# A change to a kernel

A Trainium2 kernel in raw Bass. Each change is traced through the code before it is run; then its result is given, and at the end why.

## The inputs

From the reference program:

~~~python
D_MODEL = 2048
BATCH = 1
SEQ = 256
DEPTH = 1
D_MIX = D_MODEL
D_FOURIER = D_MIX // 2
N_FOURIER_GROUPS = 4
FOURIER_GROUP = D_FOURIER // N_FOURIER_GROUPS
D_MLSTM = D_MIX - D_FOURIER
N_MLSTM_HEADS = 4
HEAD_V = D_MLSTM // N_MLSTM_HEADS
HEAD_QK = HEAD_V // 2
D_QK = N_MLSTM_HEADS * HEAD_QK
N_GATES = 4 * N_MLSTM_HEADS
D_IN = D_FOURIER + 2 * D_QK + 2 * D_MLSTM + N_GATES
CHUNK = 64
D_FF = 5632
CONV_W = 3
N_MOD = 6
EPS = 1e-6
M_INIT = -1e30
SSM_WIDTH = 1024
SSM_GROUP = 16
SSM_GROUPS = SSM_WIDTH // SSM_GROUP
SSM_STATE = 64
DT_MIN = 1e-3
DT_MAX = 1e-1
N_HEADS = 16
N_KV = 4
HEADS_PER_KV = N_HEADS // N_KV
HEAD_DIM = 64
CMP_LEN = 32
CMP_STRIDE = 16
CMP_HID = 256
SEL_BLOCK = 64
N_SEL = 16
WINDOW = 512
Q_BLOCK = 128
SEL_FORCE = 1e4
NEG_INF = -1e30
N_BUCKETS = 32
MAX_DIST = 1024
Q_COLS = N_HEADS * HEAD_DIM
KV_COLS = N_KV * HEAD_DIM
NSA_GATE_COLS = 3 * N_HEADS
IN_COLS = SSM_WIDTH + Q_COLS + 6 * KV_COLS + NSA_GATE_COLS + 2 * D_MODEL
def setup_inputs(seed=0):
    out = dict(first_inputs(seed))
    for name, value in second_inputs(seed + 1).items():
        if name != "x":
            out[name + "_2"] = value
    return out
def setup_inputs(seed=0):
    import zlib
    import numpy as np
    out = dict(_drawn_inputs(seed))
    spreads = {}
    factors = {'norm1_w': 6.776,
     'mlstm_norm_w': 8.0,
     'norm2_w': 7.417,
     'b_conv': 7.484,
     'ssm_a_re_2': 200.0,
     'cmp_pos_2': 6.415,
     'ffn2_post_g_2': 3.473,
     'ssm_a_im_2': 31.44,
     'ssm_log_dt_2': 33.72,
     'ssm_b_re_2': 43.624,
     'ssm_b_im_2': 43.52,
     'ssm_c_re_2': 43.784,
     'ssm_c_im_2': 43.64}
    for name, (base, spread) in spreads.items():
        noise = np.random.default_rng([zlib.crc32(name.encode()), seed]).standard_normal(out[name].shape)
        drawn = base * np.exp(spread * noise) if base else spread * noise
        out[name] = jnp.asarray(drawn.astype(out[name].dtype))
    for name, factor in factors.items():
        out[name] = (out[name] * factor).astype(out[name].dtype)
    return out
~~~

## The kernel

This version passes the check below. Parts that the changes do not touch are left out, as marked.

~~~python
import math
from contextlib import ExitStack
import numpy as np
import concourse.bass as bass
from concourse import mybir
F32 = mybir.dt.float32
F32R = mybir.dt.float32r
ACT = mybir.ActivationFunctionType
ALU = mybir.AluOpType
AX = mybir.AxisListType
ds = bass.ds
P = 128
T = 256
MT = T // P
D = 2048
KC = D // P
# ... lines 17 to 20 left out
UNIT = 2048
SLOTS = 4
HALF = 1024
ADA = 32
# ... lines 25 to 27 left out
GB_IN2 = GA_IN2 + D
# ... lines 29 to 31 left out
ST = 32
TWO_PI = 2 * math.pi
ROUND = 1.5 * 2.0 ** 23
class Steps:
    def __init__(self, eng, sem):
        self.eng, self.sem, self.n = eng, sem, 0
    def then(self, ins):
        self.n += 1
# ... lines 40 to 46 stand in the diff
            order.append((f"down{n}{part}", chunks, True))
    ffn(0)
    ffn(1)
    order += [("in2", 28, True), ("cmp", 4, False), ("merge", 64, True),
              ("out2", 16, True)]
    ffn(2)
    plan, unit, split, direct = {"ada": (0, 0, 0, ADA)}, ADA, 0, 0
# ... lines 54 to 60 stand in the diff
    ctx = ExitStack()
    def sem(name):
        return ctx.enter_context(nc.semaphore(name))
    base = 16512
    here = [base]
    def sb(name, cols, dt=F32, at=None, parts=P):
        at = here[0] if at is None else at
        t = nc.alloc_sbuf_tensor_at(name, [parts, cols], dt, offset=at)
        here[0] = max(here[0], at + (4 * cols + 31) // 32 * 32)
        return t
    stage = sb("stage", SLOTS * UNIT)
    w_hi = sb("w_hi", 2 * UNIT, F32R)
    w_lo = sb("w_lo", 2 * UNIT, F32R)
    xt_hi = sb("xt_hi", KC * T, F32R)
    xt_lo = sb("xt_lo", KC * T, F32R)
    XN = here[0]
    x_nat = sb("x_nat", MT * D)
# ... lines 78 to 81 left out
    f_nat = sb("f_nat", MT * D)
    RB = here[0]
    row = sb("row", D)
# ... lines 85 to 87 left out
    scale_cols = sb("scale_cols", 2 * KC)
    csilu = sb("csilu", KC)
# ... lines 90 to 112 left out
    wg_raw = sb("wg_raw", KC * 48)
    wg_hi = sb("wg_hi", KC * 48, F32R, at=FN)
    wg_lo = sb("wg_lo", KC * 48, F32R, at=FN + 3072)
    g_nat = sb("g_nat", MT * 48)
    ecols = sb("ecols", 32)
    dcols = sb("dcols", 64)
    SEL = here[0]
    sel1 = sb("sel1", 4 * P, parts=4)
    ones1 = sb("ones1", T, parts=4)
# ... lines 122 to 128 stand in the diff
    rowtab = sb("rowtab", 6 * P, at=TT)
    pt2 = sb("pt2", 28 * T, at=OV)
    swp = sb("swp", 4 * T, at=OV + 28672)
    v_nat = sb("v_nat", 4 * T, at=OV + 32768)
    o_nat = sb("o_nat", MT * 1024, at=OV + 36864)
    raw_k = sb("raw_k", 16 * 60, at=OV + 36864)
    raw_v = sb("raw_v", 16 * 60, at=OV + 40960)
    soft = sb("soft", 2 * 384, at=OV + 45056)
# ... lines 137 to 163 left out
    cc = sb("cc", 2 * 8 * P, at=base + 2 * UNIT * 4)
# ... lines 165 to 171 left out
    WR = base + SLOTS * UNIT * 4
# ... lines 173 to 179 left out
    backs = [sb("back_even", 4 * 512, at=WR + 24576), sb("back_odd", 4 * 512, at=base + 3 * UNIT * 4)]
    assert here[0] <= nc.sbuf_usable_end, (here[0], nc.sbuf_usable_end)
    ps = ctx.enter_context(nc.psum_tensor("ps", [P, 8 * 512], F32))
    gates_dram = nc.dram_tensor("gates_scratch", [2, D], F32).ap()
    rev_dram = nc.dram_tensor("rev_scratch", [16, P, 384], F32).ap()
    landed = [sem(f"landed{s}") for s in range(SLOTS)]
    late_in = [sem(f"late_in{s}") for s in range(4)]
    hi_made = sem("hi_made")
    split_made = sem("split_made")
    split_used = sem("split_used")
# ... lines 190 to 193 left out
    names = """const_in tab_in tab_ready tab_turned cols_made c_in c_turned csilu_made mod_made x_in
        ada_acc late_acc mod_turned norm_ssq norm_var norm_std norm_xhat norm_rs piece_made norm_turned norm_scaled norm_hi norm_done
        tile_copied rows_taken wg_in wg_split_hi wg_split g_rows g_rows_copied g_made g_copied
# ... lines 197 to 209 left out
    S = {n: sem(n) for n in names}
# ... lines 211 to 217 left out
    def bank(b, a=0, n=512, parts=P):
        return ps[0:parts, b * 512 + a:b * 512 + a + n]
    def chunk(t, k, m=None):
        return t[:, k * T:(k + 1) * T] if m is None else t[:, k * T + m * P:k * T + (m + 1) * P]
    def slot(s):
        return stage[:, s * UNIT:(s + 1) * UNIT]
# ... lines 224 to 235 left out
    def _(sp):
        def load(name, body_units, n_iter, fetch):
            first, split, direct, _ = plan[name]
            is_direct = name == "cmp"
            used, before = (direct_used, direct) if is_direct else (split_made, split)
            def body(i, fresh):
                for u in range(body_units):
                    moves = fetch(i, u)
                    if name == "ada":
                        if u >= SLOTS or not fresh:
# ... lines 246 to 251 stand in the diff
                        sp.wait_ge(S["bt_made"], 8)
                    if name == "merge" and fresh and u == 3:
                        sp.wait_ge(S["y_made"], 16)
                    for dst, src in moves:
                        sp.dma_start(dst, src).then_inc(landed[u % SLOTS], 16)
# ... lines 257 to 263 stand in the diff
                start = 0
            if n_iter - start == 1:
                body(start, False)
            elif n_iter > start:
                with sp.Fori(start, n_iter) as i:
                    body(i, False)
        def tiles(w, off=0):
            view = w.rearrange("(k p) n -> p k n", p=P)
            return lambda i, u: [(slot(u % SLOTS).rearrange("p (k n) -> p k n", n=P),
                                  view[:, :, ds(i * 4 * P + (off + u * P), P)])]
        def rows(w, r0, per_half, off=0):
            view = w[r0:r0 + 2 * P * per_half, :].rearrange("(c k p) n -> c p k n", p=P, k=2)
            return lambda i, u: [(slot(u % SLOTS).rearrange("p (k n) -> p k n", k=2),
                                  view[u % per_half][:, :, ds(i * HALF + (off + u // per_half * HALF), HALF)])]
        def pairs(ws, offs, f0):
            views = [w.rearrange("(k p) n -> p k n", p=P) for w in ws]
            return lambda i, u: [(slot(u % SLOTS).rearrange("p (k n) -> p k n", n=P),
                                  views[u % 2][:, :, ds(i * 2 * P + (offs[u % 2] + (f0 + u // 2) * P), P)])]
        def load_ffn(n):
            f = ffn_w[n]
            for part, (f0, chunks) in enumerate(PARTS):
                load(f"up{n}{part}", 4, chunks // 2, pairs(f["up"], f["off"], f0))
                per_half = chunks // 2
                if per_half % SLOTS == 0:
                    load(f"down{n}{part}", per_half, 2, rows(f["down"], f0 * P, per_half))
                else:
                    load(f"down{n}{part}", 2 * per_half, 1, rows(f["down"], f0 * P, per_half))
        ada = I["w_ada"].rearrange("(k p) n -> k p n", p=P)
# ... lines 292 to 297 stand in the diff
        load("in2", 4, 7, tiles(I["w_in_2"]))
        def fetch_cmp(i, u):
            w = I["cmp_k_w1_2"] if u < 2 else I["cmp_v_w1_2"]
            view = w.rearrange("(h k p) n -> h p k n", p=P, k=8)
            return [(slot(u).rearrange("p (k n) -> p k n", n=256), view[u % 2])]
        load("cmp", 4, 1, fetch_cmp)
        in2 = I["w_in_2"].rearrange("(k p) n -> p k n", p=P)
        halves = [I[n].rearrange("(k p) n -> p k n", p=P) for n in ("ssm_glu_w1_2", "ssm_glu_w2_2", "nsa_w_o_2")]
        def fetch_merge(i, u):
            to = slot(u).rearrange("p (k n) -> p k n", n=P)
# ... lines 308 to 313 left out
        load("merge", 4, 16, fetch_merge)
        load("out2", 8, 2, rows(I["w_out_2"], 0, 8))
        load_ffn(2)
        sp.wait_ge(S["x_made"], 6)
        sp.dma_start(out.rearrange("b (m p) d -> p (b m) d", p=P),
                     x_nat[:, :].rearrange("p (m d) -> p m d", m=MT)).then_inc(S["out_done"], 16)
        sp.wait_ge(S["out_done"], 16)
    @block.gpsimd
    def _(pool):
# ... lines 323 to 343 left out
        for dst, src in loads:
            pool.dma_start(dst, src).then_inc(S["tab_in"], 16)
# ... lines 346 to 355 left out
        for dst, src in ((dft1, "k_dft1"), (dft2, "k_dft2")):
            pool.dma_start(dst[:, :].rearrange("p (k n) -> p k n", n=512),
                           I[src].rearrange("(k p) n -> p k n", p=P)).then_inc(S["dft_in"], 16)
        ada = I["w_ada"].rearrange("(k p) n -> k p n", p=P)
        def late_source(n):
            at = 2 * D + n // 32 * D + n % 2 * HALF
            return ada[n % 32 // 2][:, at:at + HALF]
        for n in (2, 3, 0, 1, *range(4, 64)):
            if n >= 4:
                pool.wait_ge(S["late_acc"], n - 3)
            elif n < 2:
                pool.wait_ge(S["norm_turned"], 8)
            pool.dma_start(late_ring[n % 4][:, :], late_source(n)).then_inc(late_in[n % 4], 16)
        pool.wait_ge(S["mod_made"], 3)
        pool.dma_start(gates_dram[0].rearrange("(k p) -> p k", p=P), mod[:, 32:48]).then_inc(S["gate_out"], 16)
        pool.wait_ge(S["gate_out"], 16)
        rows_in = [0]
        def spread_row(src, at=0):
            if rows_in[0]:
                pool.wait_ge(S["row_used"], rows_in[0])
            rows_in[0] += 1
            pool.dma_start(row[:, at:D], src.partition_broadcast(P)).then_inc(S["row_in"], 16)
        pool.wait_ge(S["g_made"], 1)
# ... lines 379 to 390 stand in the diff
        spread_row(gates_dram[0])
        pool.wait_ge(S["norm_turned"], 16)
        for n in range(96, 128):
            if n >= 100:
                pool.wait_ge(S["late_acc"], n - 3)
            pool.dma_start(late_gate[n % 4][:, :], late_source(n)).then_inc(late_in[n % 4], 16)
        pool.wait_ge(S["mod_made"], 6)
# ... lines 398 to 433 left out
        pool.wait_ge(S["wg_split"], 2)
# ... lines 435 to 464 left out
        pool.wait_ge(split_used, plan["merge"][1] + 66)
        spread_row(I["mix_post_g_2"][0])
        spread_row(I["ffn2_post_g_2"][0])
    rows_index = {n: r for r, n in enumerate(["in_rows", "out1", "down00", "down01", "down10", "down11",
                                              "out2", "down20", "down21"])}
    def rows_cols(half, m, n=0, width=HALF, swapped=False):
        at = m * HALF + n * 512
# ... lines 472 to 493 left out
    def up_phase(eng, split, s2, s3, s1, chunks, split_down, pending=nothing, norm_rest=nothing, unroll=False):
# ... lines 495 to 535 left out
    def half_done(eng, name, half):
        eng.wait_ge(split_used, plan[name][1] + plan[name][3] // 2 * (half + 1) + 2)
# ... lines 538 to 544 left out
    def gates(pe, n, turn_index):
        for k in range(KC):
# ... lines 547 to 549 left out
            last = pe.matmul(bank(0, 0, T, n), wl, chunk(xt_hi, k), start=False, stop=k == KC - 1)
# ... lines 551 to 559 left out
    def _(act):
        link = Steps(act, act_step)
        act.sem_inc(S["tile_copied"], 4)
        def split(name, per_body, i, u):
            first, before, _, _ = plan[name]
            loads = 2 if name == "merge" and u == 2 else 1
            earlier = first // SLOTS
            if first > plan["merge"][0] and u % SLOTS == 2:
                earlier += 16
            act.wait_ge(landed[u % SLOTS], (earlier + loads * (u // SLOTS + 1 + i * (per_body // SLOTS))) * 16)
            act.wait_ge(split_used, before + u + 1 + i * per_body)
            n = HALF if name == "merge" and u == 3 else UNIT
            if name == "merge" and u == 0:
                act.activation(w_hi[:, 0:HALF], stage[:, 0:HALF], ACT.Copy).then_inc(S["mg_half_hi"], 1)
                act.activation(w_hi[:, HALF:UNIT], stage[:, HALF:UNIT], ACT.Copy).then_inc(hi_made, 1)
                return
            act.activation(w_hi[:, u % 2 * UNIT:u % 2 * UNIT + n], stage[:, u % SLOTS * UNIT:u % SLOTS * UNIT + n],
                           ACT.Copy).then_inc(hi_made, 1)
        def squares(e, src, k):
# ... lines 579 to 583 left out
            if PIECES[e] == 4:
                half, m = divmod(k, 2)
                part, to = src[:, m * D + half * HALF:m * D + (half + 1) * HALF], ps[:, 0:HALF]
            else:
                part, to = src[:, k * D:(k + 1) * D], ps[:, 2048:4096]
# ... lines 589 to 592 left out
        def square_sum(e, src, first=0):
            for k in range(first, PIECES[e]):
                squares(e, src, k)
            root(e)
        def second_tile(n, e):
            act.wait_ge(S["norm_rs"], e + 1)
            act.activation(f_nat[:, D:2 * D], x_nat[:, D:2 * D], ACT.Copy, scale=stats[:, 9:10]).then_inc(S["norm_xhat"], 1)
# ... lines 600 to 607 left out
        def ffn(n, e_post):
            conv = ffn_w[n]["conv"]
            for part, (f0, chunks) in enumerate(PARTS):
                name, q0 = f"up{n}{part}", n * FC + f0
                before, pb = plan[name][1], PAIR_BANK[part]
# ... lines 613 to 648 left out
        act.activation(csilu[:, :], bank(4, 0, KC), ACT.Silu).then_inc(S["csilu_made"], 1)
# ... lines 650 to 653 left out
        split("in_tiles", 4, 0, 0)
        norm_split(0)
        def copy_tile(i, s):
            act.activation(projt[:, ds(i * 4 * T + s * T, T)], bank(s, 0, T),
                           ACT.Copy).then_inc(S["tile_copied"], 1)
        split("in_tiles", 4, 0, 1)
        split("in_tiles", 4, 0, 2)
        copy_tile(0, 0)
        split("in_tiles", 4, 0, 3)
        copy_tile(0, 1)
        with act.Fori(1, 4) as i:
            for u in range(4):
                split("in_tiles", 4, i, u)
# ... lines 667 to 670 left out
        for u in range(2):
            split("in_rows", 16, 0, u)
            copy_tile(3, u + 2)
        for u in range(2, 16):
            split("in_rows", 16, 0, u)
            if u == 9:
                half_done(act, "in_rows", 0)
# ... lines 678 to 684 left out
        act.activation(wg_hi[:, 0:KC * 16].rearrange("p (k n) -> p k n", n=16),
                       wg_raw[:, :].rearrange("p (k n) -> p k n", n=48)[:, :, 0:16],
                       ACT.Copy).then_inc(S["wg_split_hi"], 1)
        half_done(act, "in_rows", 1)
# ... lines 689 to 710 left out
        for h in range(HEADS1):
# ... lines 712 to 715 left out
            if h >= 2:
                split("out1", 16, 0, h - 2)
# ... lines 718 to 720 left out
        split("out1", 16, 0, 2)
        for g in range(4):
            if g == 2:
                split("out1", 16, 0, 3)
# ... lines 725 to 727 left out
        for u in range(4, 16):
            split("out1", 16, 0, u)
# ... lines 730 to 739 left out
        def copy_tile2(i, s):
            act.activation(pt2[:, ds(i * 4 * T + s * T, T)], bank(s, 0, T),
                           ACT.Copy).then_inc(S["tile_copied"], 1)
# ... lines 743 to 752 left out
        for u in range(2):
            act.wait_ge(split_used, plan["in2"][1] + 29 + u)
# ... lines 755 to 775 left out
        act.wait_ge(S["wg_split"], 2)
# ... lines 777 to 836 left out
        mb = plan["merge"][1]
        sg_a, sg_b, sg_2 = (sgates[:, k * T:(k + 1) * T] for k in range(3))
        def merge(i, fresh):
            split("merge", 4, i, 0)
            if not fresh:
# ... lines 842 to 844 left out
            if not fresh:
# ... lines 846 to 866 left out
    def _(dve):
# ... lines 868 to 870 left out
        def split(name, per_body, i, u):
            before = plan[name][1]
            if name == "merge" and u == 0:
                dve.wait_ge(S["mg_half_hi"], i + 1)
                dve.tensor_tensor(w_lo[:, 0:HALF], stage[:, 0:HALF], w_hi[:, 0:HALF].bitcast(F32),
                                  ALU.subtract).then_inc(S["mg_half_lo"], 1)
                dve.wait_ge(hi_made, before + u + 1 + i * per_body)
                dve.tensor_tensor(w_lo[:, HALF:UNIT], stage[:, HALF:UNIT], w_hi[:, HALF:UNIT].bitcast(F32),
                                  ALU.subtract).then_inc(split_made, 1)
                return
            dve.wait_ge(hi_made, before + u + 1 + i * per_body)
            n = HALF if name == "merge" and u == 3 else UNIT
            part = slice(u % 2 * UNIT, u % 2 * UNIT + n)
            dve.tensor_tensor(w_lo[:, part], stage[:, u % SLOTS * UNIT:u % SLOTS * UNIT + n], w_hi[:, part].bitcast(F32),
                              ALU.subtract).then_inc(split_made, 1)
        def rest(dst, src, hi, signal):
            dve.tensor_tensor(dst, src, hi.bitcast(F32), ALU.subtract).then_inc(signal, 1)
        def inverse_rms(e):
# ... lines 889 to 893 left out
            dve.tensor_scalar(stats[:, 4:6], total, 1.0 / D, EPS, ALU.mult, ALU.add).then_inc(S["norm_var"], 1)
# ... lines 895 to 897 left out
        def norm_scale(e):
            inverse_rms(e)
            dve.tensor_scalar(f_nat[:, 0:D], x_nat[:, 0:D], stats[:, 8:9], None, ALU.mult).then_inc(S["norm_xhat"], 1)
        def norm_finish(n, scale, shift):
            for g in range(9):
                if g < 8:
# ... lines 904 to 906 left out
                    for k in range(2):
                        dst = turn[:, g % 2 * 512 + k * T:g % 2 * 512 + (k + 1) * T]
                        src = bank(turn_bank(n, g), k * T, T)
                        c = 2 * g + k
                        if shift is None:
                            last = dve.tensor_scalar(dst, src, scale[:, c:c + 1], None, ALU.mult)
                        else:
                            last = dve.tensor_scalar(dst, src, scale[:, c:c + 1],
# ... lines 915 to 921 left out
        def ffn(n, finish, norm_rest):
            conv = ffn_w[n]["conv"]
            def take(part, half):
                half_done(dve, f"down{n}{part}", half)
                for m in range(MT):
                    dst = f_nat[:, m * D + half * HALF:m * D + (half + 1) * HALF]
# ... lines 928 to 939 left out
            for part, (f0, chunks) in enumerate(PARTS):
# ... lines 941 to 975 left out
                def split_up(i, u):
                    split(name, 4, i, u)
                    if gating and 4 <= 4 * i + u < 36:
                        late(92 + 4 * i + u, 1)
                def pending():
                    take(0, 1)
                    if n == 0:
                        take_mod(5, bank(7, 0, 16))
# ... lines 984 to 995 left out
        def weigh(dst, src, k):
            if k == 0:
                return dve.tensor_scalar(dst, src, csilu[:, 0:1], None, ALU.mult)
            return dve.scalar_tensor_tensor(out=dst, in0=src, scalar=csilu[:, k:k + 1], in1=dst,
                                            op0=ALU.mult, op1=ALU.add)
        def ada(u):
            dve.wait_ge(landed[u % SLOTS], 16 * (u // SLOTS + 1))
            for h in range(2):
                n = 2 * u + h
                if u % KC:
                    dve.wait_ge(S["ada_acc"], n - 1)
                weigh(acc1[:, u // KC * D + h * HALF:u // KC * D + (h + 1) * HALF],
                      stage[:, u % SLOTS * UNIT + h * HALF:u % SLOTS * UNIT + (h + 1) * HALF],
                      u % KC).then_inc(S["ada_acc"], 1)
        def late(first, count):
# ... lines 1011 to 1031 stand in the diff
                              ALU.add).then_inc(S["mod_made"], 1)
        def scale_of(b):
            dve.wait_ge(S["mod_made"], 2 + 3 * b)
            link.then(dve.scalar_tensor_tensor(out=scale_cols[:, b * KC:(b + 1) * KC],
                                               in0=mod[:, 16 + 48 * b:32 + 48 * b], scalar=1.0,
                                               in1=cols[:, C_N1 + KC * b:C_N1 + KC * (b + 1)],
                                               op0=ALU.add, op1=ALU.mult))
        dve.wait_ge(S["csilu_made"], 1)
        for u in range(KC):
            ada(u)
        norm_scale(0)
        for u in range(KC, KC + 8):
            ada(u)
# ... lines 1045 to 1049 left out
        for u in range(KC + 8, ADA):
            ada(u)
        split("in_tiles", 4, 0, 0)
        dve.wait_ge(S["mod_turned"], 2)
        for b in range(2):
            take_mod(b, bank(7, 16 * b, 16))
        scale_of(0)
        norm_finish(0, scale_cols[:, 0:KC], mod[:, 0:16])
        late(0, 2)
        for t in range(1, 16):
            split("in_tiles", 4, t // 4, t % 4)
            late(2 * t, 2)
        dve.memset(v_one[:, :].rearrange("p (k n) -> p k n", n=257)[:, :, 256:257], 1.0)
        for u in range(16):
            split("in_rows", 16, 0, u)
# ... lines 1065 to 1076 stand in the diff
        dve.wait_ge(S["gt_made"], 1)
        dve.wait_ge(S["const_in"], 32)
        for k in range(4):
            last = dve.tensor_scalar(grow[:, k * T:(k + 1) * T], ps[0:4, 1024 + k * T:1024 + (k + 1) * T],
                                     bgate[0:4, k:k + 1], None, ALU.add)
        last.then_inc(S["f_dve"], 1)
        dve.wait_ge(S["f_dve"], 1)
# ... lines 1084 to 1100 left out
            last = dve.tensor_tensor_scan(way(rows1, 4 + d, d), ones1[:, :], way(rows1, d, d), NEG,
                                          ALU.mult, ALU.max)
        link.then(last)
        dve.tensor_tensor(rows1[:, 512:1024], rows1[:, 512:1024], rows1[:, 1024:1536],
                          ALU.add).then_inc(S["f_dve"], 1)
        for g in range(4):
            dve.wait_ge(S["four2"], g + 1)
            dve.tensor_copy(turn[:, g % 2 * 512:(g % 2 + 1) * 512], bank(4 + g)).then_inc(S["four2_copied"], 1)
# ... lines 1109 to 1115 stand in the diff
        dve.wait_ge(S["mask_in"], 16)
        dve.wait_ge(S["f_act"], 3)
        def exponents(h):
            dve.wait_ge(S["bcast_made"], h + 1)
            if h >= 2:
                dve.wait_ge(S["pt_made"], h - 1)
            for d in range(2):
                for s in range(2):
# ... lines 1124 to 1130 left out
        for h in range(HEADS1):
# ... lines 1132 to 1144 left out
            if h >= 2:
                split("out1", 16, 0, h - 2)
# ... lines 1147 to 1161 left out
            for m in range(MT):
                dst = h_nat[:, m * 1024 + h * 256:m * 1024 + (h + 1) * 256]
                last = dve.tensor_scalar(dst, bank(NUM[m], 0, 256), dinv[:, m:m + 1], None, ALU.mult)
            link.then(last)
            for m in range(MT):
                dst = h_nat[:, m * 1024 + h * 256:m * 1024 + (h + 1) * 256]
                last = dve.scalar_tensor_tensor(out=dst, in0=bank(NUM[2 + m], 0, 256),
# ... lines 1169 to 1175 stand in the diff
        link.then(dve.reciprocal(stats[:, 24:32], stats[:, 16:24]))
        dve.wait_ge(S["row_in"], 16)
        for m in range(MT):
            for h in range(HEADS1):
                dst = h_nat[:, m * 1024 + h * 256:m * 1024 + (h + 1) * 256]
                last = dve.scalar_tensor_tensor(out=dst, in0=dst, scalar=stats[:, 24 + m * 4 + h:25 + m * 4 + h],
                                                in1=row[:, 1024 + h * 256:1024 + (h + 1) * 256], op0=ALU.mult, op1=ALU.mult)
# ... lines 1183 to 1186 left out
        split("out1", 16, 0, 2)
        for g in range(4):
            if g == 2:
                split("out1", 16, 0, 3)
            dve.wait_ge(S["ym_turned"], g + 1)
            if g >= 2:
                dve.wait_ge(S["mix_lo"], 3 + g)
            dve.tensor_copy(turn[:, g % 2 * 512:(g % 2 + 1) * 512], bank(4 + g)).then_inc(S["ym_copied"], 1)
# ... lines 1195 to 1201 stand in the diff
            at = [slice(m * D + half * HALF, m * D + (half + 1) * HALF) for m in range(MT)]
            for m in range(MT):
                last = dve.tensor_tensor(f_nat[:, at[m]], rows_cols(half, m),
                                         row[:, half * HALF:(half + 1) * HALF], ALU.mult)
            last.then_inc(S["rows_taken"], 1)
            dve.wait_ge(S["rows_taken"], 2 * rows_index["out1"] + half + 1)
            for m in range(MT):
                dve.tensor_tensor(x_nat[:, at[m]], x_nat[:, at[m]], f_nat[:, at[m]],
                                  ALU.add).then_inc(S["piece_made"], 1)
# ... lines 1211 to 1221 stand in the diff
        take_out1(1)
        dve.sem_inc(S["x_made"], 1)
        dve.sem_inc(S["row_used"], 1)
        norm_scale(1)
        def finish0(half):
            dve.wait_ge(S["rows_taken"], 7 + half)
            dve.wait_ge(S["row_in"], 48)
            at = [slice(m * D + half * HALF, m * D + (half + 1) * HALF) for m in range(MT)]
            for m in range(MT):
                last = dve.tensor_tensor(f_nat[:, at[m]], f_nat[:, at[m]], row[:, half * HALF:(half + 1) * HALF],
# ... lines 1232 to 1241 left out
        ffn(0, finish0, lambda: norm_finish(1, scale_cols[:, KC:2 * KC], mod[:, 48:64]))
        inverse_rms(2)
        dve.wait_ge(S["row_in"], 64)
        for m in range(MT):
            at = slice(m * D, (m + 1) * D)
# ... lines 1247 to 1251 left out
        def post_norm(e, n_rows, weight, half):
            dve.wait_ge(S["row_in"], 16 * n_rows)
            for m in range(MT):
                at = slice(m * D + half * HALF, m * D + (half + 1) * HALF)
                dve.wait_ge(S["norm_ssq"], pieces_before(e) + 2 * half + m + 1)
                last = dve.tensor_tensor(f_nat[:, at], f_nat[:, at], row[:, half * HALF:(half + 1) * HALF], ALU.mult)
# ... lines 1258 to 1263 left out
            for m in range(MT):
                at = slice(m * D, (m + 1) * D)
# ... lines 1266 to 1270 left out
        ffn(1, lambda half: post_norm(4, 5, 0.5, half), lambda: norm_finish(2, cols[:, C_F1:C_F1 + KC], None))
        norm_scale(5)
        for u in range(4):
            split("in2", 4, 0, u)
            if u == 0:
                norm_finish(3, cols[:, C_MP:C_MP + KC], None)
# ... lines 1277 to 1290 left out
        dve.tensor_tensor(wg_lo[:, :], wg_raw[:, :], wg_hi[:, :].bitcast(F32), ALU.subtract).then_inc(S["wg_split"], 1)
        copy_gate_rows(dve, 48, 1)
        dve.wait_ge(S["tile_copied"], 48)
        dve.tensor_scalar(pt2[:, 8 * T:16 * T], pt2[:, 8 * T:16 * T], DH ** -0.5, None,
                          ALU.mult).then_inc(S["q_scaled"], 1)
        for br in range(2):
            src = pt2[:, (20 + 4 * br) * T:(22 + 4 * br) * T]
            dve.tensor_copy(swp[0:64, br * 512:(br + 1) * 512], src[64:128, :])
            last = dve.tensor_copy(swp[64:128, br * 512:(br + 1) * 512], src[0:64, :])
        last.then_inc(S["swapped"], 1)
        dve.wait_ge(S["pos_copied"], 1)
        for x, raw in enumerate((raw_k, raw_v)):
            for g in range(NKV):
                src = pt2[g % 2 * 64:g % 2 * 64 + 64, (16 + 2 * x + g // 2) * T:(17 + 2 * x + g // 2) * T]
                tok = src.rearrange("p (i l two) -> p two l i", l=8, two=2)
# ... lines 1306 to 1349 left out
        dve.wait_ge(S["wg_split"], 2)
# ... lines 1351 to 1461 left out
        for c in range(8):
            make_c(c)
            for pr in (2 * c, 2 * c + 1):
# ... lines 1465 to 1480 left out
                for src, dst in ((rot_r, z_r), (rot_i, z_i)):
                    for e in range(2):
                        j = 2 * pr + e
                        part = slice(pr % 2 * 512 + e * T, pr % 2 * 512 + (e + 1) * T)
                        last = dve.tensor_tensor_scan(dst[:, part], pc(4)[:, j:j + 1].to_broadcast([P, T]),
                                                      src[:, e * T:(e + 1) * T], 0.0, ALU.mult, ALU.add)
# ... lines 1487 to 1495 left out
        mb = plan["merge"][1]
# ... lines 1497 to 1512 left out
        def merge(i, fresh):
            split("merge", 4, i, 0)
            if not fresh:
                branch_a(i)
            split("merge", 4, i, 1)
            if not fresh:
                both(i)
            split("merge", 4, i, 2)
            if not fresh:
# ... lines 1522 to 1529 left out
        def take_out2(half):
            half_done(dve, "out2", half)
            for m in range(MT):
                dve.tensor_copy(f_nat[:, m * D + half * HALF:m * D + (half + 1) * HALF],
# ... lines 1534 to 1545 left out
        ffn(2, lambda half: post_norm(8, 7, 0.5, half), lambda: norm_finish(4, cols[:, C_F2:C_F2 + KC], None))
    @block.tensor
    def _(pe):
        pe.sem_inc(split_used, 2)
        def tile_unit(name, per_body, i, u, dst, xh=xt_hi, xl=xt_lo, k0=0, n=KC, w0=0, waits=True, done=True,
                      norm_index=None, start=True, stop=True):
            if waits:
                pe.wait_ge(split_made, plan[name][1] + u + 1 + i * per_body)
            at = u % 2 * UNIT + w0
            for k in range(n):
                if norm_index is not None and k % 2 == 0:
# ... lines 1557 to 1564 left out
        def rows_half(name, per_half, half, u0, split0, xh=xt_hi, xl=xt_lo, swapped=False, hid_base=None,
                      units=None, mixed=False):
            for c in units or range(per_half):
                u = u0 + c
                if mixed:
                    pe.wait_ge(S["mix_lo"], c + 1)
                pe.wait_ge(split_made, split0 + c + 1)
                if hid_base is not None:
                    pe.wait_ge(S["hid_made"], hid_base + 2 * c + 2)
                for kk in range(2):
                    k = 2 * c + kk
                    for m in range(MT):
                        a, b = chunk(xh, k, m), chunk(xl, k, m)
                        st, en = k == 0, k == 2 * per_half - 1
                        at = u % 2 * UNIT + kk * HALF
                        for n in range(2):
                            wh, wl = (w[:, at + n * 512:at + (n + 1) * 512] for w in (w_hi, w_lo))
                            pe.matmul(rows_cols(half, m, n, 512, swapped), a, wh, start=st, stop=False)
                            pe.matmul(rows_cols(half, m, n, 512, swapped), a, wl, start=False, stop=False)
                        for n in range(2):
                            wh = w_hi[:, at + n * 512:at + (n + 1) * 512]
                            last = pe.matmul(rows_cols(half, m, n, 512, swapped), b, wh, start=False, stop=en)
                last.then_inc(split_used, 1)
        def rows_phase(name, per_half, xh=xt_hi, xl=xt_lo, swapped=False, hid_base=None):
# ... lines 1589 to 1591 left out
            before = plan[name][1]
            if per_half % 2 == 0:
                with pe.Fori(0, 2) as half:
                    rows_half(name, per_half, half, 0, half * per_half + before, xh, xl, swapped, hid_base)
            else:
                for half in range(2):
                    rows_half(name, per_half, half, half * per_half, half * per_half + before, xh, xl, swapped, hid_base)
        def norm(n, groups=range(8)):
            pe.wait_ge(S["norm_xhat"], 2 * (n + 1))
            for g in groups:
                if g >= 4 and n:
                    pe.wait_ge(S["norm_scaled"], 8 * n + g - 3)
                for k in range(2):
                    for m in range(MT):
                        c = 2 * g + k
                        last = pe.transpose(bank(turn_bank(n, g), k * T + m * P, P),
                                            f_nat[:, m * D + c * P:m * D + (c + 1) * P], ident[:, :])
                last.then_inc(S["norm_turned"], 1)
        def ffn(n):
            for part, (f0, chunks) in enumerate(PARTS):
                q0 = n * FC + f0
                name = f"up{n}{part}"
                if part:
                    pe.wait_ge(S["rows_taken"], 2 * rows_index[f"down{n}0"] + 1)
                    if n == 0:
                        pe.wait_ge(S["late_acc"], 128)
                        fold(late_acc[3][:, :], 7, 0)
# ... lines 1619 to 1624 left out
                if n == 0 and part:
                    pe.wait_ge(S["mod_made"], 6)
                rows_phase(f"down{n}{part}", chunks // 2, hid_hi, hid_lo, part == 0, q0 + 2)
        pe.wait_ge(S["c_in"], 32)
        pe.transpose(bank(4, 0, KC), conv_a[0:16, 0:P], ident[0:16, 0:16]).then_inc(S["c_turned"], 1)
# ... lines 1630 to 1637 left out
        def fold(acc, b, at):
            for j in range(KC):
                last = pe.matmul(bank(b, at + j, 1), acc[:, j * P:(j + 1) * P], ones_col[:, :], start=True, stop=True)
            last.then_inc(S["mod_turned"], 1)
        for b in range(2):
            pe.wait_ge(S["ada_acc"], 32 * (b + 1))
            fold(acc1[:, b * D:(b + 1) * D], 7, 16 * b)
        pe.wait_ge(S["mod_made"], 2)
        norm(0, range(7, 8))
        with pe.Fori(0, 4) as i:
# ... lines 1648 to 1664 stand in the diff
        def four1(g):
            if g >= 2:
                pe.wait_ge(S["four1_copied"], 2 * (g - 1))
            for m in range(MT):
                for k in range(2):
                    last = pe.matmul(bank(2 * (g % 2) + m), chunk(projt, 2 * g + k, m),
                                     dft1[:, k * 512:(k + 1) * 512], start=k == 0, stop=k == 1)
            last.then_inc(S["four1"], 1)
        four1(0)
        for k in range(4):
            for m in range(MT):
                last = pe.transpose(ps[0:4, 1024 + k * T + m * P:1024 + k * T + (m + 1) * P],
                                    g_nat[:, m * 16 + 4 * k:m * 16 + 4 * k + 4], ident[:, :])
        last.then_inc(S["gt_made"], 1)
        pe.wait_ge(S["rows_taken"], 2)
        pe.wait_ge(S["f_dve"], 1)
# ... lines 1681 to 1686 stand in the diff
                    for v in range(2):
                        a = s * 512 + v * T + c * P
                        last = pe.matmul(bank(4 + g, c * T, T), four[:, a:a + P],
                                         dft2[:, s * 512 + v * T:s * 512 + (v + 1) * T],
                                         start=s + v == 0, stop=s + v == 2)
            last.then_inc(S["four2"], 1)
        pe.wait_ge(S["f_dve"], 3)
# ... lines 1694 to 1709 left out
        for h in range(HEADS1):
# ... lines 1711 to 1714 left out
                pe.wait_ge(S["num_taken"], h)
            for d in range(2):
                for m in range(MT):
                    keys = [s for s in range(2) if (s <= m if d == 0 else s >= m)]
                    for s in keys:
                        x = 2 * d + s
                        last = pe.matmul(bank(NUM[2 * d + m], 0, 257), pt1[:, x * T + m * P:x * T + (m + 1) * P],
# ... lines 1722 to 1727 stand in the diff
        pe.wait_ge(S["h_done"], 1)
        for g in range(4):
            for k in range(2):
                for m in range(MT):
                    c = 2 * g + k
# ... lines 1733 to 1743 stand in the diff
        norm(2)
        ffn(1)
        norm(3)
        def in2_tiles(i):
            for u in range(4):
                pe.wait_ge(S["tile_copied"], 4 * i + (u + 17))
                tile_unit("in2", 4, i, u, bank(u, 0, T), norm_index=None if u else 3)
# ... lines 1751 to 1764 left out
        pe.wait_ge(S["tile_copied"], 48)
        pe.wait_ge(S["wg_split"], 2)
# ... lines 1767 to 1772 left out
        for x, raw in enumerate((raw_k, raw_v)):
            pe.wait_ge(S["raw_made"], x + 1)
            for u in range(2):
                pe.wait_ge(landed[2 * x + u], 16 * (plan["cmp"][0] // SLOTS + 1))
                for k in range(8):
                    kk = 8 * u + k
                    last = pe.matmul(bank(6 + x, 0, T, 60), raw[:, kk * 60:(kk + 1) * 60],
                                     stage[:, (2 * x + u) * UNIT + k * T:(2 * x + u) * UNIT + (k + 1) * T],
# ... lines 1781 to 1932 left out
        def merge(i, fresh):
            for u in range(4):
                if u == 0:
                    pe.wait_ge(S["mg_half_lo"], i + 1)
                else:
                    pe.wait_ge(split_made, plan["merge"][1] + u + 1 + i * 4)
                if u == 0 and not fresh:
                    pe.wait_ge(S["mg_a"], i)
                if u == 1 and not fresh:
                    pe.wait_ge(S["mg_b"], i)
                if u == 2 and not fresh:
                    pe.wait_ge(S["mg_d"], i)
                if u == 3 and not fresh:
                    pe.wait_ge(S["mg_sum"], i)
                if u == 0:
                    tile_unit("merge", 4, i, u, bank(u, 0, T), n=8, waits=False, done=False, stop=False)
                    pe.wait_ge(split_made, plan["merge"][1] + 1 + i * 4)
                    tile_unit("merge", 4, i, u, bank(u, 0, T), k0=8, w0=HALF, n=8, waits=False, start=False)
                elif u == 1:
                    tile_unit("merge", 4, i, u, bank(u, 0, T), waits=False)
                elif u == 2:
# ... lines 1954 to 1966 left out
def constants():
# ... lines 1968 to 1971 left out
    for d in range(2):
        for s in range(2):
            src = s * P + np.arange(P)[:, None]
            dead = src > t[None] if d == 0 else src < t[None]
# ... lines 1976 to 2014 left out
def declare(nc, arrays):
    I = {}
    for name, a in arrays.items():
        I[name] = nc.dram_tensor(f"in_{name}", a.shape, mybir.dt.from_np(a.dtype), kind="ExternalInput").ap()
        if name in _LAYERED:
            I[name] = I[name][0]
    return I, nc.dram_tensor("out_x", (1, T, D), F32, kind="ExternalOutput").ap()
# ... lines 2022 to 2030 left out
~~~

## The check

Each version is built for the chip and then run in the instruction-level simulator with its race detector on. The run must end, and the outputs must be finite and agree with the reference within bounds. A version can fail by a data race, a semaphore race, a deadlock, NaN or inf, wrong values, a read of memory that it has not written, or a refusal by the build. The simulator fills memory that was never written with NaN and refuses most reads of bytes that still belong to an earlier tile.

## Change 1, to the kernel above

~~~diff
--- before.py
+++ after.py
@@ -40,7 +40,7 @@
         ins.then_inc(self.sem, 1)
         self.eng.wait_ge(self.sem, self.n)
 def stream_plan():
-    order = [("in_tiles", 16, True), ("in_rows", 16, True), ("out1", 16, True)]
+    order = [("in_tiles", 16, True), ("in_rows", 16, True), ("ada2", KC, None), ("out1", 16, True)]
     def ffn(n):
         for part, (_, chunks) in enumerate(PARTS):
             order.append((f"up{n}{part}", 2 * chunks, True))
@@ -54,7 +54,8 @@
     for name, n, is_split in order:
         plan[name] = (unit, split, direct, n)
         unit += n
-        split, direct = (split + n, direct) if is_split else (split, direct + n)
+        if is_split is not None:
+            split, direct = (split + n, direct) if is_split else (split, direct + n)
     return plan
 def build(nc, I, out):
     plan = stream_plan()
@@ -122,7 +123,6 @@
     acc1 = sb("acc1", 2 * D, at=OV)
     late_ring = [sb("late0", HALF, at=FN + 8192), sb("late1", HALF, at=FN + 12288),
                  sb("late2", HALF, at=RB), sb("late3", HALF, at=RB + 4096)]
-    late_pair = [sb(f"late_x{k}", HALF, at=XN + 8192 + 4096 * k) for k in range(2)]
     late_gate = [sb(f"late_f{k}", HALF, at=FN + 4096 * k) for k in range(4)]
     late_acc = [sb("acc_g1", D, at=XN), sb("acc_s2", D, at=XN + 8192), sb("acc_c2", D, at=XN),
                 sb("acc_g2", D, at=RB)]
@@ -246,6 +246,12 @@
                             sp.wait_ge(S["ada_acc"], 2 * (i * body_units + u - SLOTS + 1))
                     elif name == "in_tiles" and fresh:
                         sp.wait_ge(S["ada_acc"], 2 * (ADA - SLOTS + u + 1))
+                    elif name == "ada2" and u < SLOTS:
+                        sp.wait_ge(split_made, split - SLOTS + u + 1)
+                    elif name == "ada2":
+                        sp.wait_ge(S["late_acc"], 64 + 2 * (u - SLOTS + 1))
+                    elif name == "out1" and fresh and u < SLOTS:
+                        sp.wait_ge(S["late_acc"], 64 + 2 * (KC - SLOTS + u + 1))
                     elif u >= SLOTS or not fresh:
                         sp.wait_ge(used, before + (i * body_units + u - SLOTS + 1))
                     if name == "merge" and fresh and u == 2:
@@ -257,7 +263,7 @@
             kind_before = {"cmp": (split_made, plan["cmp"][1]), "merge": (direct_used, 4)}
             if name in kind_before:
                 sp.wait_ge(*kind_before[name])
-            if name in ("ada", "in_tiles") or name in kind_before:
+            if name in ("ada", "in_tiles", "ada2", "out1") or name in kind_before:
                 body(0, True)
                 start = 1
             else:
@@ -292,6 +298,7 @@
         load("ada", 16, 2, lambda i, u: [(slot(u % SLOTS), ada[u][:, i * D:(i + 1) * D])])
         load("in_tiles", 4, 4, tiles(I["w_in"]))
         load("in_rows", 8, 2, rows(I["w_in"], 0, 8, off=2048))
+        load("ada2", KC, 1, lambda i, u: [(slot(u % SLOTS), ada[u][:, 4 * D:5 * D])])
         load("out1", 8, 2, rows(I["w_out"], 0, 8))
         load_ffn(0)
         load_ffn(1)
@@ -379,12 +386,6 @@
         pool.wait_ge(S["late_acc"], 64)
         pool.dma_start(mask1[:, :].rearrange("p (k n) -> p k n", n=T), I["k_mask"]).then_inc(S["mask_in"], 16)
         spread_row(I["mlstm_norm_w"], D - 1024)
-        pool.wait_ge(S["mod_turned"], 4)
-        for n in range(64, 96):
-            if n >= 66:
-                pool.wait_ge(S["late_acc"], n - 1)
-            pool.dma_start(late_pair[n % 2][:, :], late_source(n)).then_inc(late_in[n % 2], 16)
-        pool.wait_ge(S["late_acc"], 96)
         pool.wait_ge(S["mod_turned"], 5)
         pool.dma_start(x_nat[:, :].rearrange("p (m d) -> p m d", m=MT),
                        I["x"].rearrange("b (m p) d -> p (b m) d", p=P)).then_inc(S["x_in"], 16)
@@ -1011,21 +1012,21 @@
             for n in range(first, first + count):
                 k, h = n % 32 // 2, n % 2
                 if n < 64:
-                    src = late_ring[n % 4]
+                    src = late_ring[n % 4][:, :]
                     dve.wait_ge(late_in[n % 4], 16 * (n // 4 + 1))
                 elif n < 96:
-                    src = late_pair[n % 2]
-                    dve.wait_ge(late_in[n % 2], 16 * (16 + (n - 64) // 2 + 1))
+                    src = stage[:, k % SLOTS * UNIT + h * HALF:k % SLOTS * UNIT + (h + 1) * HALF]
+                    dve.wait_ge(landed[k % SLOTS], 16 * ((plan["ada2"][0] + k) // SLOTS + 1))
                 else:
-                    src = late_gate[n % 4]
-                    dve.wait_ge(late_in[n % 4], 16 * ((32 if n % 4 < 2 else 16) + (n - 96) // 4 + 1))
+                    src = late_gate[n % 4][:, :]
+                    dve.wait_ge(late_in[n % 4], 16 * (16 + (n - 96) // 4 + 1))
                 if k:
                     dve.wait_ge(S["late_acc"], n - 1)
                 elif n < 32:
                     dve.wait_ge(S["norm_xhat"], 2)
                 elif 64 <= n < 96:
                     dve.wait_ge(S["mod_turned"], 3)
-                weigh(late_acc[n // 32][:, h * HALF:(h + 1) * HALF], src[:, :], k).then_inc(S["late_acc"], 1)
+                weigh(late_acc[n // 32][:, h * HALF:(h + 1) * HALF], src, k).then_inc(S["late_acc"], 1)
         def take_mod(b, src):
             dve.wait_ge(S["mod_turned"], b + 1)
             dve.tensor_tensor(mod[:, 16 * b:16 * b + 16], src, cols[:, C_ADA + 16 * b:C_ADA + 16 * b + 16],
@@ -1065,12 +1066,12 @@
             late(32 + 2 * u, 2)
             if u == 2:
                 take_mod(2, bank(7, 0, 16))
-        take_mod(3, bank(1, 0, 16))
         dve.wait_ge(S["wg_split_hi"], 1)
         dve.tensor_tensor(wg_lo[:, 0:KC * 16].rearrange("p (k n) -> p k n", n=16),
                           wg_raw[:, :].rearrange("p (k n) -> p k n", n=48)[:, :, 0:16],
                           wg_hi[:, 0:KC * 16].bitcast(F32).rearrange("p (k n) -> p k n", n=16),
                           ALU.subtract).then_inc(S["wg_split"], 1)
+        late(64, 2)
         copy_gate_rows(dve, 16, 0)
         dve.wait_ge(S["g_made"], 1)
         dve.tensor_copy(g_nat[:, 0:32], bank(0, T, 32)).then_inc(S["g_copied"], 1)
@@ -1109,7 +1110,9 @@
             dve.wait_ge(S["four2_hi"], g + 1)
             at = slice(g * 512, (g + 1) * 512)
             rest(xt_lo[:, at], turn[:, g % 2 * 512:(g % 2 + 1) * 512], xt_hi[:, at], S["mix_lo"])
-            late(64 + 4 * g, 4)
+            late(66 + 4 * g, 4)
+            if g == 1:
+                take_mod(3, bank(7, 0, 16))
         dve.wait_ge(S["ec_made"], 1)
         dve.tensor_copy(ecols[:, :], bank(2, 0, 32)).then_inc(S["ec_copied"], 1)
         dve.wait_ge(S["ec_copied"], 1)
@@ -1169,7 +1172,11 @@
                                                 scalar=dinv[:, 2 + m:3 + m],
                                                 in1=dst, op0=ALU.mult, op1=ALU.add)
             last.then_inc(S["num_taken"], 1)
-            late(80 + h, 1)
+            if h < 3:
+                late(82 + 5 * h, 5 if h < 2 else 4)
+            else:
+                take_mod(4, bank(4, 0, 16))
+                scale_of(1)
         dve.wait_ge(S["h_ssq"], 8)
         dve.tensor_scalar(stats[:, 8:16], stats[:, 8:16], 1.0 / DV, EPS, ALU.mult, ALU.add).then_inc(S["h_var"], 1)
         dve.wait_ge(S["h_std"], 1)
@@ -1195,7 +1202,6 @@
             dve.wait_ge(S["ym_hi"], g + 1)
             at = slice((4 + g) * 512, (5 + g) * 512)
             rest(xt_lo[:, at], turn[:, g % 2 * 512:(g % 2 + 1) * 512], xt_hi[:, at], S["mix_lo"])
-            late(84 + 2 * g, 2)
         def take_out1(half):
             half_done(dve, "out1", half)
             dve.wait_ge(S["row_in"], 32)
@@ -1211,11 +1217,6 @@
             dve.wait_ge(S["piece_made"], 2 * half + 2)
         for u in range(4, 16):
             split("out1", 16, 0, u)
-            if u in (4, 5):
-                late(92 + 2 * (u - 4), 2)
-            if u == 7:
-                take_mod(4, bank(7, 0, 16))
-                scale_of(1)
             if u == 9:
                 dve.wait_ge(S["x_in"], 32)
                 take_out1(0)
@@ -1648,17 +1649,16 @@
             for u in range(4):
                 pe.wait_ge(S["tile_copied"], 4 * i + (u + 1))
                 tile_unit("in_tiles", 4, i, u, bank(u, 0, T), norm_index=None if u else 0)
+        pe.wait_ge(S["tile_copied"], 20)
+        at_rows1 = plan["in_rows"][1]
+        rows_half("in_rows", 8, 0, 0, at_rows1, units=range(2))
         pe.wait_ge(S["late_acc"], 32)
         fold(late_acc[0][:, :], 7, 0)
-        pe.wait_ge(S["tile_copied"], 20)
-        at_rows1 = plan["in_rows"][1]
-        rows_half("in_rows", 8, 0, 0, at_rows1)
+        rows_half("in_rows", 8, 0, 0, at_rows1, units=range(2, 8))
         pe.wait_ge(S["mod_made"], 3)
         rows_half("in_rows", 8, 1, 8, at_rows1 + 8)
-        pe.wait_ge(S["late_acc"], 64)
+        pe.wait_ge(S["wg_split"], 1)
         pe.wait_ge(S["rows_taken"], 1)
-        fold(late_acc[1][:, :], 1, 0)
-        pe.wait_ge(S["wg_split"], 1)
         gates(pe, 16, 0)
         pe.wait_ge(S["dft_in"], 32)
         pe.wait_ge(S["g_copied"], 1)
@@ -1681,6 +1681,11 @@
         for g in range(4):
             if g < 3:
                 four1(g + 1)
+            if g == 1:
+                pe.wait_ge(S["late_acc"], 64)
+                fold(late_acc[1][:, :], 7, 0)
+            if g == 3:
+                pe.wait_ge(S["mod_made"], 4)
             pe.wait_ge(S["four1_copied"], 2 * (g + 1))
             for c in range(2):
                 for s in range(2):
@@ -1722,6 +1727,9 @@
                                          v_one[:, s * 1028 + h * 257:s * 1028 + (h + 1) * 257],
                                          start=s == keys[0], stop=s == keys[-1])
             last.then_inc(S["num_made"], 1)
+            if h == 2:
+                pe.wait_ge(S["late_acc"], 96)
+                fold(late_acc[2][:, :], 4, 0)
         pe.wait_ge(S["num_taken"], 4)
         at_out1 = plan["out1"][1]
         rows_half("out1", 8, 0, 0, at_out1, units=range(2), mixed=True)
@@ -1733,11 +1741,7 @@
                     last = pe.transpose(bank(4 + g, k * T + m * P, P),
                                         h_nat[:, m * 1024 + c * P:m * 1024 + (c + 1) * P], ident[:, :])
             last.then_inc(S["ym_turned"], 1)
-        rows_half("out1", 8, 0, 0, at_out1, units=range(2, 6), mixed=True)
-        pe.wait_ge(S["late_acc"], 96)
-        fold(late_acc[2][:, :], 7, 0)
-        rows_half("out1", 8, 0, 0, at_out1, units=range(6, 8), mixed=True)
-        pe.wait_ge(S["mod_made"], 5)
+        rows_half("out1", 8, 0, 0, at_out1, units=range(2, 8), mixed=True)
         rows_half("out1", 8, 1, 8, at_out1 + 8)
         norm(1)
         ffn(0)
~~~

### Trace

1. Hunks in order.
- `stream_plan`: adds an `ada2` entry of 16 units with kind `None`; unit numbers of later phases move by 16 and split and direct counts do not.
- `late_pair` (XN+8192, XN+12288) is deleted.
- SP: new waits for `ada2` and for the first four units of `out1`; both take the peeled first body; a new `load("ada2", ...)`.
- Pool: the 32 loads for n = 64..95 go, with their waits on `mod_turned` 4 and `late_acc` 96.
- DVE `late`: n = 64..95 read `stage` and wait on `landed`; the `late_in` target for n >= 96 changes.
- DVE: `take_mod(3)` moves to g == 1, bank 7; `take_mod(4)` and `scale_of(1)` move to h == 3, bank 4; the `late` calls are regrouped.
- PE: fold 0 goes after two `in_rows` units, fold 1 to bank 7 at g == 1, fold 2 to bank 4 after h == 2; some waits go.

2. Unit numbers. `in_tiles` starts at 32, `in_rows` at 48, `ada2` at 64, `out1` at 80. Split counts before them are 0, 16, 32, 32. Each slot has 16 loads before `ada2`, so k = 0 waits `landed[0]` at 16*(64//4+1) = 272, the 17th load. k = 7 waits `landed[3]` at 16*(71//4+1) = 288, the 18th on slot 3. k = 15 waits for the 20th. ACT's `out1` u = 0 uses `first // SLOTS` = 20 and waits for the 21st. Later phases shift by exactly four loads per slot, and the printed formulas take `first` from the plan.

3. May `ada2` overwrite a slot too early? For u < 4, SP waits `split_made` at 32-4+u+1 = 29+u, which is `in_rows` unit 12+u. DVE signals that after `hi_made`, so both readers are finished. For u = 4 the wait is `late_acc` 66, after n = 65, the second half of unit 0. For u = 15 it is 88, after n = 87, unit 11. Each count releases the slot's own last reader.

4. `out1` with u = 0..3 waits `late_acc` 90, 92, 94, 96. Unit 12 is n = 88 and 89, so 90 is exact; unit 15 ends at 96. For u = 4 the wait is `split_made` 33. The second body with u = 0 takes 32+8-4+1 = 37. The peeled body leaves `start` = 1 and `n_iter - start == 1`, so each half loads once; `ada2` with `n_iter` 1 loads once.

5. Could `landed` be met by the wrong increments? A slot's next DMA is issued only after `late_acc` or `split_made` shows that its reader passed its own wait. The Trainium skill's DMA page warns about two DMAs in flight on one semaphore; for `ada2` and `out1` at most one per slot is in flight.

6. Source data. The old `late_source(64)` is columns 2D+2D = 4D of `ada[0]`, with h adding HALF. The new load takes `ada[u][:, 4D:5D]`, and `late` reads `k % SLOTS * UNIT + h * HALF`. The bytes agree, fp32 SBUF operands for DVE.

7. Coverage of n. `late(64, 2)` gives 64, 65. Then g = 0..3 give 66..69, 70..73, 74..77, 78..81. Then h = 0 gives 82..86, h = 1 gives 87..91, h = 2 gives 92..95. None is missed or repeated, and `wait_ge(late_acc, n - 1)` still waits for the same half's previous write.

8. Accumulator reuse. `acc_c2` shares XN with `acc_g1`; n = 64 and 65 wait `mod_turned` 3, the end of fold 0. `acc_s2` at XN+8192 is now read later, by fold 1. Does anything write it first? `late_pair` is gone, and the `x` load waits `mod_turned` 5, which follows folds 1 and 2 on PE. Fold 2 itself follows `late_acc` 96, so the dropped pool wait is implied.

9. `late_in` for n = 96..99: each ring slot had 16 loads from n < 64, so the target 16*(16+0+1) is the 17th on all four. Slots 0 and 1 no longer receive the extra 16 loads, so the special case rightly goes.

10. Fold 0 between `in_rows` units. PE runs units 0 and 1, then waits `late_acc` 32, reached during `in_tiles`. DVE at u == 2 needs `split_used` 19 through ACT, which PE's unit 0 supplies, then waits `mod_turned` 3. No cycle forms. Is the open group in half 0 harmed by `start=True` in bank 7? The Trainium skill's PSUM page limits the clear to the bank written. The body of `rows_cols` is partly left out; half 1 is still guarded by `mod_made` 3.

11. Fold 1 in bank 7. Before the g loop PE waits `rows_taken` 2, so the row results are taken. Fold 1 is issued at g == 1, `late_acc` 64 being long met. DVE takes it in its own g == 1, after `four2` 2, which PE signals after the fold. `four2` for g = 3 writes bank 4+3 = 7, and `wait_ge(S["mod_made"], 4)` precedes it. DVE reaches that increment with `late(70, 4)`; n = 72 needs unit 4, loaded at `late_acc` 66. No cycle there.

12. Removed `late_acc` 64 before `gates`: it served fold 1 in bank 1, and `wg_split` 1 comes from DVE after `late(62, 2)` anyway. `gates` writes bank 0 after `rows_taken` 1. `four1(0)` uses banks 0 and 1, and no `mod` read remains in bank 1.

13. Splits of `out1` inside the h loop. At h = 2 ACT and DVE need unit 0, issued at `late_acc` 90; DVE reaches 92 at the end of h = 1. Unit 1 needs 92, unit 2 needs 94 and unit 3 needs 96, all reached by the end of h = 2. Does DVE at h = 1 need ACT work from h = 2? `num_made` 2 feeds it, and the printed order shows no such need; parts of ACT's h loop are left out.

14. Fold 2 in bank 4. PE issues it after `num_made` of h = 2 and waits `late_acc` 96, which DVE gives after reading that head's numerators. Head 3 of PE then runs before DVE's `take_mod(4, bank(4, 0, 16))`, with no `mod_made` wait. That is safe only if head 3 leaves bank 4 alone. The value of `NUM` and the score and broadcast banks are left out. PE waits `num_taken` 4 before the first `out1` half, which fits numerators in that half's banks. The printed lines show no clash.

15. Release of bank 4. The next printed write is `ym_turned` g = 0, after `h_done` 1, which DVE issues after `take_mod(4)`. The removed `mod_made` 5 before half 1 also covered the `ym` copies from banks 4..7. Unit 7 with `mixed=True` waits `mix_lo` 8, signalled after the g = 3 copy, which closes it.

16. `scale_of(1)` waits `mod_made` 5; increments arrive in the order 4 at g == 1 and 5 at h == 3. `late(96, ...)` starts later, in `ffn(0)`, so the sixth fold is unaffected.

17. Weighing. Slot releases, counts, sources and folds all close on printed lines. The riskiest new access is fold 2 in bank 4 between heads 2 and 3; its later overwrite is closed by `pe.wait_ge(S["h_done"], 1)`, while head 3's banks rest on unseen lines. The forecast is a pass, with a bank 4 clash the main remaining risk.

Verdict before the run: it passes the check (chance of passing: 80 in 100).

### Result

The version passed the check. It also gave the right result on a Trainium2 chip.

## Why change 1 passed

A near version failed with a data race:

~~~text
RaceCondition: Single-core race (core 0)
WRITE(stage_49) without proper synchronization with prior op READ(stage_49) which is Activation instruction #62, but this WRITE is only synchronized with Activation instructions through #61. The current op is SDMA packets on HWDGE queue of SP (qSPDynamicHW) engines 0,1,2,3,4,5,6,7,8,9,10,11,12,13,14,15 (#64 on engine 0).
Prior Instruction I-1923 : ACT Activation wait:S[split_used]>=29 out=[dt.float32r@w_hi_50_set:[[4096, 128], [1, 2048]]] in=[dt.float32@stage_49_set:[[8192, 128], [1, 2048]], 0, 1, 0] func=ActivationFunctionType.Copy  update:S[hi_made]++1
[cut]
~~~

From that version to this one:

~~~diff
--- before.py
+++ after.py
@@ -247,5 +247,7 @@
                     elif name == "in_tiles" and fresh:
                         sp.wait_ge(S["ada_acc"], 2 * (ADA - SLOTS + u + 1))
-                    elif name == "ada2" and u >= SLOTS:
+                    elif name == "ada2" and u < SLOTS:
+                        sp.wait_ge(split_made, split - SLOTS + u + 1)
+                    elif name == "ada2":
                         sp.wait_ge(S["late_acc"], 64 + 2 * (u - SLOTS + 1))
                     elif name == "out1" and fresh and u < SLOTS:
~~~

The likeliest place to break is the first reuse of the `stage` slots by `ada2`. `load("ada2", ...)` follows `in_rows` at once on SP, and ACT and DVE both still read the last four `in_rows` units from those slots.

The deciding line is `sp.wait_ge(split_made, split - SLOTS + u + 1)`. `split` is 32 for `ada2`, so u = 0..3 wait for 29..32, which are `in_rows` units 12..15. DVE raises `split_made` only after `hi_made`, so each value shows that both readers of the slot have finished.

The near version tested only `name == "ada2" and u >= SLOTS`. In the peeled `body(0, True)`, u < 4 fell through to `u >= SLOTS or not fresh`, which is false, so no wait was issued. SP's last wait was then the one for `in_rows` unit 15: 16 + (8 + 7 - 4 + 1) = 28, which covers unit 11.

The message fits. The ACT read waits `split_used` >= 29 = 16 + 12 + 1, so it is unit 12 in slot 0, and the write was synchronized only with the Activation before it. The writer is likely `ada2` u = 0, since the message does not name the load.

The rule, an ordered release by every reader before a DMA overwrites a slot, comes from the message and the code.

The trace in hindsight. Step 3 decided it: it recounts `split_made` 29 + u as `in_rows` units 12 + u and names both readers. The near version fails exactly where that wait is missing. 

Steps 10, 13 and 14 rested partly on left-out lines: the bodies of `rows_cols` and ACT's head loop, and the value of `NUM` with the score and broadcast banks. The result settles them for this kernel: no cycle was met, and bank 4 is free for fold 2 while head 3 runs. The correct result on the chip agrees with this. Step 17 named bank 4 as the riskiest access; the fault shown by a run was in the slot hand-over of step 3.

To carry over. When a new phase is put into a shared ring of DMA slots, work out the wait for each of its first loads and check that it covers every reader of the previous phase's last load in that slot, especially where a peeled first pass skips the general wait.
